# A change to a kernel

A Trainium2 kernel in raw Bass. Each change is traced through the code before it is run; then its result is given, and at the end why.

## The inputs

From the reference program:

~~~python
D_MODEL = 1024
BATCH = 1
SEQ = 1024
DEPTH = 2
DEC_BATCH = 8
DEC_SEQ = 1
PAST_LEN = 2048
PAGE_SIZE = 128
N_EVEN = (DEPTH + 1) // 2
N_ODD = DEPTH // 2
C_CONV = D_MODEL // 2
CONV_W = 3
H_FOX = 8
HD_FOX = (D_MODEL // 2) // H_FOX
D_FOX = H_FOX * HD_FOX
H_GLA = 4
DK_GLA = (D_MODEL // 2) // H_GLA
DV_GLA = D_MODEL // H_GLA
GATE_RANK = 16
GLA_TAU = 16.0
GLA_CHUNK = 64
D_FF = 4 * D_MODEL
Q_BLOCK = 128
EPS = 1e-6
kernel_name = "hybrid_conv_fox_gla_decoder_step"
~~~

The reference program's inputs, by name, type and shape:

~~~text
x_prompt: float32 [1, 1024, 1024]
x_sample: float32 [8, 1, 1024]
c_prompt: float32 [1, 1024]
c_sample: float32 [8, 1024]
cache_k: float32 [160, 1, 128, 8, 64]
cache_v: float32 [160, 1, 128, 8, 64]
cache_logf: float32 [160, 1, 128, 8]
page_table: int32 [8, 16]
state_conv: float32 [8, 1, 2, 512]
state_gla: float32 [8, 1, 4, 128, 256]
g_mix: float32 [2, 1024]
g_ffn: float32 [2, 1024]
w_ada: float32 [2, 1024, 6144]
b_ada: float32 [2, 6144]
w_in_even: float32 [1, 1024, 3080]
b_f: float32 [1, 8]
g_q: float32 [1, 64]
g_k: float32 [1, 64]
w_conv: float32 [1, 3, 512]
w_out_even: float32 [1, 1024, 1024]
w_in_odd: float32 [1, 1024, 3088]
w_gk: float32 [1, 16, 512]
b_gk: float32 [1, 512]
g_o: float32 [1, 256]
w_out_odd: float32 [1, 1024, 1024]
w_ff1: float32 [2, 1024, 4096]
w_ff2: float32 [2, 4096, 1024]
~~~

## The kernel

This version passes the check below. Parts that the changes do not touch are left out, as marked.

~~~python
from contextlib import ExitStack
import concourse.bass as bass
from concourse import mybir
F32 = mybir.dt.float32
F32R = mybir.dt.float32r
BF16 = mybir.dt.bfloat16
I32 = mybir.dt.int32
U32 = mybir.dt.uint32
ALU = mybir.AluOpType
ACT = mybir.ActivationFunctionType
X = mybir.AxisListType.X
ds = bass.ds
P = 128
D = 1024
KT = D // P
SEQ = 1024
NB = SEQ // P
NS = 8
T = NS + SEQ
CH = T // 3
NC = NS + 1
# ... lines 22 to 24 left out
NG, DK, DV = 4, 128, 256
CHUNK = 64
TAU = 16.0
# ... lines 28 to 30 left out
class V:
    def __init__(self, c, g=0, L=0):
        self.c, self.g, self.L = c, g, L
        self.v = c + g * L if L else c
    def plus(self, n):
        return V(self.c + n, self.g, self.L)
    def times(self, m):
        return V(self.c * m, self.g, self.L * m)
    @property
    def half(self):
        assert self.L % 2 == 0
        return V(self.c // 2, self.g, self.L // 2)
    @property
    def par(self):
        assert self.L % 2 == 0
        return self.c % 2
class Link:
    def __init__(self, eng, sem):
        self.eng, self.sem, self.n = eng, sem, V(0)
# ... lines 50 to 53 left out
def loop(eng, n, per, body, link=None, links=0, peel=0):
    for j in range(peel):
        body(V(j))
    n -= peel
    inner, body = body, lambda i: inner(i.plus(peel))
    full = n // per
    start = link.n if link else None
    if full > 1:
        with eng.Fori(0, full) as g:
            if link:
                link.n = V(start.c, g, per * links)
            for j in range(per):
                body(V(j, g, per))
            if link:
                assert link.n.c == start.c + per * links, (link.n.c - start.c, per)
        if link:
            link.n = V(start.c + full * per * links)
        done = full * per
    else:
        done = 0
    for j in range(done, n):
        body(V(j))
def build(nc, x_prompt, x_sample, c_prompt, c_sample, cache_k, cache_v, cache_logf, page_table, state_conv,
# ... lines 77 to 80 left out
    with ExitStack() as ctx:
        slab_start = (nc.sbuf_base + 31) // 32 * 32
        def at(name, shape, dt, offset):
            return nc.alloc_sbuf_tensor_at(name, shape, dt, offset=offset)
# ... lines 85 to 89 left out
        TILE = T * 4
        A0 = slab_start
        B0 = A0 + KT * TILE
        C0 = B0 + KT * TILE
# ... lines 94 to 96 left out
        def put(name, shape, dt=F32):
            o = top[0]
            top[0] += size(shape, dt)
            return at(name, shape, dt, o)
# ... lines 101 to 104 left out
        tmp = put("tmp", [P, 2, T])
        ident = put("ident", [P, P])
        ones = put("ones", [P, P])
        pairmask = put("pairmask", [P, P])
        eye8 = put("eye8", [P, 8, 8])
# ... lines 110 to 148 left out
        gob = put("gob", [P, DV])
        wgk = put("wgk", [P, NG * DK])
        bcum = put("bcum", [P, T])
        qe = put("qe", [P, T])
        ke = put("ke", [P, T])
        scanm = put("scanm", [P, SEQ])
        S = tmp[:, 0, 3 * DV:4 * DV]
        kdn = put("kdn", [P, 2, 2, P])
# ... lines 157 to 166 stand in the diff
        xT = at("xT", [P, KT, T], F32, A0)
        hh = at("hh", [P, KT, T], F32R, B0)
        hl = at("hl", [P, KT, T], F32R, C0)
        hid = [at(n, [P, 2, 2, T], F32R, F0 + i * 4 * TILE) for i, n in enumerate(("hid_hi", "hid_lo"))]
        ada = at("ada", [P, 4, KT, 512], F32, B0)
        xin = at("xin", [P, NB, D], F32, F0)
        vec1 = at("vec1", [P, P], F32, W0)
        vec2 = at("vec2", [16, P], F32, W0 + 512)
        c9 = at("c9", [NC, D], F32, W0 + 1024)
        c9e = at("c9e", [NC, D], F32, W0 + 1024 + 4096)
        xs = at("xs", [NS, D], F32, W0 + 1024 + 8192)
        sconv = at("sconv", [16, 512], F32, W0 + 1024 + 12288)
        scT = at("scT", [P, KT, NC], F32, W0 + 1024 + 12288 + 2048)
        modrow = at("modrow", [NC, 2, 512], F32, W0 + 16384)
# ... lines 181 to 186 stand in the diff
        ya = at("ya", [P, 4, T], F32, F0 + 16384)
        sq8 = at("sq8", [NS, 2, 512], F32, C0)
        crow = at("crow", [10, 512], F32, C0 + 8192)
        sqs = at("sqs", [P, 2, NB, NH * HD], F32, B0)
        qT = at("qT", [HD + 2, SEQ], F32, B0)
        kT = at("kT", [HD + 2, SEQ], F32, B0 + 4096)
        PT = at("PT", [P, NB * (NB + 1) // 2 * P], F32, B0 + 8192)
        rden = at("rden", [P, SEQ], F32, B0 + 26624)
        qbc = at("qbc", [P, 512], F32, B0 + 30720)
        mx8 = at("mx8", [P, 8], F32, B0 + 32768)
        small = at("small", [P, 32], F32, B0 + 32768 + 32)
# ... lines 198 to 200 left out
        LT = at("LT", [P, NH, P], F32, B0)
        TB = at("TB", [P, NH, P], F32, B0 + 4096)
        LN = at("LN", [8, NH, P], F32, B0 + 8192)
        ptot = at("ptot", [P, NH], F32, B0 + 12288)
# ... lines 205 to 216 stand in the diff
        def acc(par):
            return ps[:, 3 * par:3 * par + 3, 0:CH]
        def thirds(ap):
            return ap.rearrange("p (c n) -> p c n", c=3)
        def sem(name):
            return ctx.enter_context(nc.semaphore(name))
# ... lines 223 to 228 left out
        acc_done = sem("acc_done")
        acc_free = [sem("acc_free0"), sem("acc_free1")]
        passed = sem("passed")
# ... lines 232 to 243 left out
        sq_ready = sem("sq_ready")
# ... lines 245 to 251 left out
        x_spilled = sem("x_spilled")
# ... lines 253 to 304 left out
        gb_rs = sem("gb_rs")
        gb_out = sem("gb_out")
        g_stored = sem("g_stored")
# ... lines 308 to 324 stand in the diff
        wie = w_in_even[0].rearrange("(k p) n -> p k n", p=P)
        woe = w_out_even[0].rearrange("(k p) n -> p k n", p=P)
        wio = w_in_odd[0].rearrange("(k p) n -> p k n", p=P)
        woo = w_out_odd[0].rearrange("(k p) n -> p k n", p=P)
        E_IN, O_IN = w_in_even.shape[2], w_in_odd.shape[2]
        U_IN, U_OUT, U_MLP = [0, 97], [25, 122], [33, 130]
        T_NORM, T_IN, T_OUT, T_MLP = [0, 34, 195, 229], [1, 196], [26, 221], [35, 230]
# ... lines 332 to 339 left out
        def all_read(eng, t):
            eng.wait_ge(acc_free[0], (t + 1) // 2)
            eng.wait_ge(acc_free[1], t // 2)
        def done(t, nn):
            return t.plus(1 - nn).v
        @block.sync
        def _(sp):
# ... lines 347 to 372 left out
            def load_unit(u, src):
                if u.c >= 2 or u.L:
                    sp.wait_ge(w_split, u.plus(-1).v)
                sp.sem_inc(passed, 1)
                dst = stage[:, u.c % 2, :]
                if len(src.shape) == 3:
                    dst = dst.rearrange("p (k n) -> p k n", n=P)
                sp.dma_start(dst, src).then_inc(w_loaded[u.par], 16)
            def in_units(base, w, col, n, per=4):
                loop(sp, n, per, lambda i: load_unit(i.plus(base), w[:, :, ds(i.times(P).plus(col).v, P)]), peel=2)
            def mlp_units(l):
                base = U_MLP[l]
# ... lines 385 to 424 left out
            def load_pages(b):
                if b.c or b.L:
                    sp.wait_ge(k_used, b.times(8).v)
                sp.sem_inc(passed, 1)
                sp.dma_start(qbc[:, :], qstore[ds(b.v, 1), :].to_broadcast([P, 512])).then_inc(qbc_in, 16)
                for j in range(16):
# ... lines 431 to 435 left out
                    sp.sem_inc(passed, 1)
# ... lines 437 to 443 left out
            sp.wait_ge(x_spilled, 16)
            sp.wait_ge(y_ready, KT)
            sp.dma_start(xT[:, :, :], xstore.rearrange("p (k n) -> p k n", k=KT)).then_inc(x_back, 16)
            for i in (6, 7):
                load_unit(V(U_OUT[0] + i), woe[:, :, i * P:(i + 1) * P])
            mlp_units(0)
            sp.wait_ge(gate_cleared, 1)
            sp.dma_start(gob[:, :], g_o.to_broadcast([P, DV])).then_inc(gate_loaded, 16)
            sp.dma_start(wgk[P - 16:P, :], w_gk[0]).then_inc(gate_loaded, 16)
# ... lines 453 to 472 stand in the diff
                sp.dma_start(y_prompt[0, b * P:(b + 1) * P, :], ynat[:, b, :]).then_inc(outs, 16)
            sp.wait_ge(y_kept, NB + 1)
            sp.dma_start(y_sample.rearrange("b s d -> (b s) d"), ysn[:, :]).then_inc(outs, 16)
            sp.wait_ge(outs, 16 * (NB + 1))
            sp.wait_ge(gla_stored, 16 * NG)
# ... lines 478 to 495 left out
        def _(pool):
# ... lines 497 to 523 left out
            def split(u, used=None):
                if used is None and u.c >= 4:
                    used = V(used_at[u.c - 4])
                if used is not None:
                    pool.wait_ge(acc_done, used.v)
                pool.wait_ge(w_loaded[u.par], u.half.times(16).plus(16).v)
                pool.sem_inc(passed, 1)
# ... lines 531 to 536 left out
            for l in range(DEPTH):
# ... lines 538 to 543 left out
                if l == 0:
                    pool.wait_ge(prep_dve, 6)
                    def head(h):
# ... lines 547 to 550 left out
                        pool.sem_inc(passed, 1)
                        link(pool.tensor_copy(Psum[:, :], PT[:, 0:SEQ]))
                        for j in range(1, NB):
                            pool.wait_ge(a_p, n.plus(2 + sum(1 for q in key_pieces if 1 <= q[0] <= j)).v)
                            o = Psum[:, j * P:SEQ]
                            add = pool.tensor_tensor(o, o, PT[:, key_at[j]:key_at[j] + SEQ - j * P], ALU.add)
# ... lines 557 to 572 left out
                base, done = U_MLP[l], T_MLP[l] - 2 * l - 2
# ... lines 574 to 582 left out
        def _(pe):
            def turn(out, in_):
                k = in_.shape[0]
                return pe.transpose(out, in_, ident[0:k, 0:k])
# ... lines 587 to 598 left out
            def gemm(u, t):
                pe.wait_ge(w_split, u.plus(1).v)
                s = u.c % 4
                product(t, [(whi[:, s, k * P:(k + 1) * P], wlo[:, s, k * P:(k + 1) * P], hh[:, k, :], hl[:, k, :])
                            for k in range(KT)])
# ... lines 604 to 766 left out
            def head(h, odd):
                n = h.times(NP)
                first = not (h.c or h.L)
# ... lines 770 to 773 left out
                pe.sem_inc(passed, 1)
# ... lines 775 to 777 left out
                if not first:
                    pe.wait_ge(a_p, n.v)
                    pe.sem_inc(passed, 1)
# ... lines 781 to 785 left out
                for p, (i, c, lo, w) in enumerate(query_pieces):
                    if p >= 2:
                        pe.wait_ge(a_max, n.plus(p - 1).v)
                    pe.sem_inc(passed, 1)
# ... lines 790 to 800 left out
                pe.sem_inc(passed, 1)
# ... lines 802 to 807 left out
                def scores(p):
# ... lines 809 to 811 left out
                    pe.sem_inc(passed, 1)
# ... lines 813 to 819 left out
                pe.wait_ge(vp_ready, h.half.plus(1).v if h.L else h.c // 2 + 1)
                if not odd and not first:
                    pe.wait_ge(a_pair, h.half.v)
                for p, (j, c, lo, w) in enumerate(key_pieces):
# ... lines 824 to 826 left out
                    pe.sem_inc(passed, 1)
# ... lines 828 to 833 left out
                pe.sem_inc(passed, 1)
# ... lines 835 to 850 left out
            gemm_pair(V(U_IN[1]), V(T_IN[1]), h_ready, 2)
            loop(pe, 6, 4, lambda i: gemm(i.plus(U_IN[1] + 2), i.plus(T_IN[1] + 2)), peel=2)
            gemm(V(U_IN[1] + 8), V(T_IN[1] + 8))
            def values(i):
# ... lines 855 to 860 stand in the diff
                    last = pe.matmul(ps[:, c, 0:CH], wgh[:, :], tmp[:, 1, c * CH:(c + 1) * CH], start=True, stop=True)
                last.then_inc(g_pe, 1)
                pe.wait_ge(g_dve, h.times(6).plus(6).v)
                n = h.times(NB)
                first = not (h.c or h.L)
                def scores(b):
                    cols = slice(NS + b * P, NS + (b + 1) * P)
                    pe.matmul(ps[:, 0, 0:P], ke[:, cols], qe[:, cols], start=True, stop=True).then_inc(gb_a, 1)
                    turn(ps[:, 1, 0:P], bcum[:, cols]).then_inc(gb_a, 1)
                def turned(b):
                    m = n.plus(b)
                    pe.wait_ge(gb_out, m.plus(1).v)
                    if b or not first:
                        pe.wait_ge(g_trk, m.v)
                    pe.sem_inc(passed, 1)
                    for e in range(2):
                        last = turn(ps[:, 6, e * P:(e + 1) * P],
                                    tmp[:, 0, DV * (b % 2) + e * P:DV * (b % 2) + (e + 1) * P])
                    last.then_inc(g_tr, 1)
                scores(0)
                for b in range(NB):
                    m = n.plus(b)
                    pe.wait_ge(gb_scores, m.plus(1).v)
                    pe.wait_ge(gb_kd, m.plus(1).v)
# ... lines 885 to 890 stand in the diff
                    O = ps[:, 2 + b % 2, 0:DV]
                    pe.matmul(O, aT[:, b % 2, :], v, start=True, stop=False, skip_group_check=True)
                    state = h.times(2 * NB + 1).plus(2 * b + 1)
                    pe.matmul(ps[:, 4, 0:DV], kdn[:, b % 2, 0, :], v, start=True, stop=True).then_inc(gb_kv, 1)
                    pe.wait_ge(gb_state, state.v)
                    pe.matmul(ps[:, 5, 0:DV], kdn[:, b % 2, 1, :], v, start=True, stop=True).then_inc(gb_kv, 1)
                    for c in range(2):
                        half = slice(CHUNK * c, CHUNK * (c + 1))
                        if c:
                            if b:
                                turned(b - 1)
# ... lines 902 to 933 stand in the diff
            all_read(pe, T_MLP[1] + 160)
            for b in range(NB + 1):
                if b >= 2:
                    pe.wait_ge(y_kept, b - 1)
                for k in range(KT):
                    if b < NB:
                        last = turn(ps[:, 2 * (b % 2) + k // 4, (k % 4) * P:(k % 4 + 1) * P],
# ... lines 941 to 945 left out
        def _(act):
            link = Link(act, act_link)
            def rsqrt(out, in_, n, sem, read=None, read_count=None):
                if read is None:
                    link(act.activation(out, in_, ACT.Ln, bias=eps[0:out.shape[0], 0:1], scale=1.0 / n))
                else:
                    act.activation(out, in_, ACT.Ln, bias=eps[0:out.shape[0], 0:1], scale=1.0 / n).then_inc(read, 1)
                    act.wait_ge(read, read_count)
                act.activation(out, out, ACT.Exp, scale=-0.5).then_inc(sem, 1)
            def norm(n, last_tiles=None):
                l, w = n // 2, n % 2
                for k in range(KT):
                    if last_tiles is not None:
                        t = V(last_tiles + k)
                        act.wait_ge(acc_free[t.par], t.half.plus(1).v)
                    if k >= 3:
                        act.wait_ge(sq_added, (KT - 1) * n + k - 2)
                    act.activation(tmp[:, k % 2, :] if k else sqsum[:, :], xT[:, k, :], ACT.Square).then_inc(sq_ready, 1)
# ... lines 964 to 966 left out
                for k in range(KT):
                    act.wait_ge(norm_scaled, KT * n + k + 1)
                    link(act.activation(tmp[:, k % 2, NS:T], tmp[:, k % 2, NS:T], ACT.Identity,
                                        bias=modT[:, l, 24 * w + k, NS:NC], scale=gain[:, n, k, NS:NC]))
                    act.wait_ge(norm_affine, KT * n + k + 1)
                    act.activation(hh[:, k, :], tmp[:, k % 2, :], ACT.Copy).then_inc(norm_hi, 1)
            def token_tile(i, t, nn, keep):
                act.wait_ge(acc_done, done(t, nn))
                if i.c >= 2 or i.L:
                    act.wait_ge(nat_done, i.plus(-1).v)
                act.activation(thirds(tmp[:, i.c % 2, :]), acc(t.par), ACT.Copy).then_inc(tmp_full, 1)
                act.activation(keep, ps[:, 3 * t.par, 0:NS], ACT.Copy).then_inc(acc_free[t.par], 1)
            def mlp(l):
                t0, nn = T_MLP[l], 2 * l + 2
                def up(i, t):
                    for j in range(2):
                        q = i.times(2).plus(2 * NPAIR * l + j)
                        act.wait_ge(acc_done, done(t.plus(j), nn))
# ... lines 985 to 987 left out
                        act.activation(thirds(tmp[:, j, :]), acc(tt.par), ACT.Relu).then_inc(acc_free[tt.par], 1)
                        act.wait_ge(hid_squared, q.plus(1).v)
                        act.activation(hid[0][:, i.c % 2, j, :], tmp[:, j, :], ACT.Copy).then_inc(hid_hi_ready, 1)
# ... lines 991 to 993 left out
            act.activation(c9e[:, :], c9[:, :], ACT.Exp, scale=-1.0).then_inc(silu_pos, 1)
            for k in range(KT):
                act.wait_ge(xt_done, k + 1)
                act.activation(xT[:, k, NS:T].rearrange("p (a n) -> p a n", a=2),
                               ps[:, 2 + 2 * (k % 2):4 + 2 * (k % 2), :], ACT.Copy).then_inc(xt_kept, 1)
            act.wait_ge(xt_kept, KT)
            def modulation(i):
# ... lines 1001 to 1003 left out
                act.activation(modrow[:, i.c % 2, :], ps[0:NC, 6 + i.c % 2, :], ACT.Copy).then_inc(mod_rows, 1)
# ... lines 1005 to 1007 left out
            def residual_out(l):
                act.wait_ge(h_ready, KT * (2 * l + 1))
                act.dma_start(xstore.rearrange("p (k n) -> p k n", k=KT), xT[:, :, :]).then_inc(x_spilled, 16)
            residual_out(0)
            loop(act, 12, 2, lambda i: token_tile(i, i.plus(T_IN[0]), 1, sF[:, ds(i.v, 1), :].rearrange("p a n -> p (a n)")), peel=2)
            def conv(c):
                t = c.times(3).plus(T_IN[0] + 12)
                act.wait_ge(acc_done, done(t, 1))
                if c.c < 2 and not c.L:
                    act.wait_ge(nat_done, 12)
                else:
                    u = c.times(3).plus(T_IN[0] + 12 - 6 + 1)
                    act.wait_ge(acc_free[u.par], u.half.plus(1).v)
                act.activation(thirds(tmp[:, c.c % 2, :]), acc(t.par), ACT.Copy).then_inc(acc_free[t.par], 1)
# ... lines 1022 to 1032 left out
            act.activation(lft[:, :, :], lft[:, :, :], ACT.Ln, bias=1.0).then_inc(prep_act, 1)
            act.wait_ge(prep_dve, 4)
            rsqrt(rsq[:, :], rsq[:, :], HD, prep_act)
            def sequence(b):
                act.wait_ge(d_dve, b.times(6).plus(2 + 3).v)
                act.activation(PBx[:, :, :], PBx[:, :, :], ACT.Exp).then_inc(d_act, 1)
            def head(h, odd):
                n = h.times(NP)
                first = not (h.c or h.L)
# ... lines 1042 to 1045 left out
                act.activation(qT[:, :].rearrange("p (a n) -> p a n", a=2), ps[0:HD + 2, 4:6, :], ACT.Copy).then_inc(a_q, 1)
# ... lines 1047 to 1052 left out
                for p, (j, c, lo, w) in enumerate(key_pieces):
                    act.wait_ge(a_st, n.plus(p + 1).v)
                    o = key_at[j] + lo - j * P
                    act.activation(PT[:, o:o + w], ps[:, 4 + p % 2, 0:w], ACT.Exp).then_inc(a_p, 1)
                act.wait_ge(a_den, h.plus(1).v)
                if not odd and not first:
                    act.wait_ge(a_pair, h.half.v)
                act.activation(rden[rows, :].rearrange("p (a n) -> p a n", a=2), ps[rows, 0:2, :], ACT.Ln).then_inc(a_lnd, 1)
            def pair(p):
# ... lines 1062 to 1064 left out
                act.activation(rden[:, :], rden[:, :], ACT.Exp, scale=-1.0).then_inc(a_rden, 1)
# ... lines 1066 to 1069 left out
            for k in range(4):
                act.activation(hh[:, k, :], ya[:, k, :], ACT.Copy).then_inc(y_hi, 1)
            act.activation(hh[:, 4:8, 0:NS], ysam[:, :, :], ACT.Copy).then_inc(y_hi, 1)
            for c in range(4):
                act.activation(hh[:, 4 + c, NS:T].rearrange("p (b n) -> p b n", n=P), QK[:, 0, :, c * P:(c + 1) * P],
                               ACT.Copy).then_inc(y_hi, 1)
# ... lines 1076 to 1079 left out
            def query_or_key(i, k):
                t = i.plus(T_IN[1] + 4 * k)
                act.wait_ge(acc_done, done(t, 3))
                if not k and not i.c and not i.L:
                    act.wait_ge(x_spilled, 32)
                act.activation(qk1[:, ds(i.times(2).plus(k).v, 1), :].rearrange("p o (c n) -> p (o c) n", c=3),
                               acc(t.par), ACT.Copy).then_inc(acc_free[t.par], 1)
            for k in range(2):
                loop(act, 4, 2, lambda i: query_or_key(i, k), peel=2 if k == 0 else 0)
            loop(act, 8, 2, lambda i: token_tile(i.plus(13), i.plus(T_IN[1] + 8), 3,
                                                 vs_f[:, ds(i.v, 1), :].rearrange("p a n -> p (a n)")))
            t = V(T_IN[1] + 16)
# ... lines 1092 to 1097 stand in the diff
                link(act.activation(tmp[:, 0, :], tmp[:, 0, :], ACT.Exp))
                act.activation(tmp[:, 0, :], tmp[:, 0, :], ACT.Ln, bias=1.0).then_inc(g_act, 1)
# ... lines 1100 to 1105 stand in the diff
                act.wait_ge(g_dve, g.plus(5).v)
                act.activation(tmp[:, 0, NS:T], tmp[:, 0, NS:T], ACT.Exp, scale=1.0 / TAU).then_inc(g_act, 1)
                first = not (h.c or h.L)
                def keys(b):
                    m = h.times(NB).plus(b)
                    act.wait_ge(gb_a, m.times(2).plus(2).v)
                    if b >= 2 or not first:
# ... lines 1113 to 1161 stand in the diff
            tt, stt = dve.tensor_tensor, dve.scalar_tensor_tensor
            def add_square(n, k):
                dve.wait_ge(sq_ready, KT * n + k + 1)
                tt(sqsum[:, :], sqsum[:, :], tmp[:, k % 2, :], ALU.add).then_inc(sq_added, 1)
                dve.wait_ge(sq_added, (KT - 1) * n + k)
            def norm(n):
# ... lines 1168 to 1171 left out
                def low(k):
                    dve.wait_ge(norm_hi, KT * n + k + 1)
                    tt(hl[:, k, :], tmp[:, k % 2, :], hh[:, k, :].bitcast(F32), ALU.subtract).then_inc(h_ready, 1)
                for k in range(KT):
                    if k >= 2:
                        dve.wait_ge(h_ready, KT * n + k - 1)
                    tt(tmp[:, k % 2, :], xT[:, k, :], rstd[:, :], ALU.mult).then_inc(norm_scaled, 1)
# ... lines 1179 to 1188 left out
            def residual(t, nn, f, l, comp):
                dve.wait_ge(acc_done, done(t, nn))
# ... lines 1191 to 1197 left out
                stt(out=x2, in0=ps[:, s + 1:s + 3, 0:CH], scalar=modT[:, l, m, NS:NC], in1=x2,
                    op0=ALU.mult, op1=ALU.add).then_inc(acc_free[t.par], 1)
                dve.wait_ge(acc_free[t.par], t.half.plus(1).v)
# ... lines 1201 to 1206 left out
            def mlp(l):
                t0, nn = T_MLP[l], 2 * l + 2
                def up(i, t):
                    for j in range(2):
                        q = i.times(2).plus(2 * NPAIR * l + j)
                        tj = t.plus(j)
                        dve.wait_ge(acc_free[tj.par], tj.half.plus(1).v)
                        tt(tmp[:, j, :], tmp[:, j, :], tmp[:, j, :], ALU.mult).then_inc(hid_squared, 1)
# ... lines 1215 to 1241 left out
            def modulation(i):
                dve.wait_ge(mod_turned, i.plus(1).v)
                n = i.times(4).v
                tt(modA[:, ds(n, 4), :], ps[:, 4 + i.c % 2, 0:4 * NC].rearrange("p (f c) -> p f c", f=4),
                   vecT[:, ds(n, 4)].unsqueeze(2).to_broadcast([P, 4, NC]), ALU.add).then_inc(ada_kept, 1)
# ... lines 1247 to 1340 left out
            def sequence_scores(b):
# ... lines 1342 to 1352 left out
                dve.tensor_reduce(mx8[:, :], sc[:, :, :].rearrange("p g h -> p h g"), X, ALU.max).then_inc(d_dve, 1)
                dve.wait_ge(d_pe, b.times(4).plus(2 + 1).v)
                link(dve.tensor_reduce(small[0:8, 0:1], ps[0:8, 7, 0:P], X, ALU.max))
                dve.tensor_scalar(small[0:8, 8:16], ident[0:8, 0:8], small[0:8, 0:1], None, ALU.mult).then_inc(d_dve, 1)
# ... lines 1357 to 1360 left out
            def sequence_sums(b):
                dve.wait_ge(d_act, b.plus(1).v)
                dve.tensor_reduce(small[:, 16:24], PBx[:, :, :].rearrange("p g h -> p h g"), X, ALU.add).then_inc(d_dve, 1)
# ... lines 1364 to 1373 left out
            def head(h):
                n = h.times(NP)
                first = not (h.c or h.L)
# ... lines 1377 to 1384 left out
                for p, (i, c, lo, w) in enumerate(query_pieces):
                    dve.wait_ge(a_s, n.plus(p + 1).v)
                    dve.tensor_reduce(peaks[:, i, c:c + 1], ps[:, 4 + p % 2, 0:w], X, ALU.max).then_inc(a_max, 1)
# ... lines 1388 to 1421 left out
            dve.memset(kdn[:, :, :, :], 0.0)
            dve.memset(wgk[:, :], 0.0).then_inc(gate_cleared, 1)
            link(dve.memset(scanm[:, :], 1.0))
# ... lines 1425 to 1444 stand in the diff
                dve.wait_ge(g_act, h.times(4).plus(2).v)
                stt(out=qe[:, NS:T], in0=qh[:, NS:T], scalar=DK ** -0.5, in1=tmp[:, 0, NS:T], op0=ALU.mult, op1=ALU.mult
                    ).then_inc(g_dve, 1)
                dve.wait_ge(g_act, h.times(4).plus(3).v)
                link(tt(ke[:, NS:T], kh[:, NS:T], tmp[:, 0, NS:T], ALU.mult))
# ... lines 1450 to 1457 stand in the diff
                dve.memset(S[:, :], 0.0).then_inc(gb_state, 1)
                def masked(b):
# ... lines 1460 to 1464 left out
                def scaled(b):
                    m = h.times(NB).plus(b)
                    dve.wait_ge(gb_rs, m.plus(1).v)
                    if b >= 2:
# ... lines 1469 to 1474 stand in the diff
                    if b + 1 < NB:
# ... lines 1476 to 1530 stand in the diff
                tt(hl[:, k, :], qk1[:, k, :], hh[:, k, :].bitcast(F32), ALU.subtract).then_inc(y_ready, 1)
            out_proj(1)
# ... lines 1533 to 1562 left out
~~~

## The check

Each version is built for the chip and then run in the instruction-level simulator with its race detector on. The run must end, and the outputs must be finite and agree with the reference within bounds. A version can fail by a data race, a semaphore race, a deadlock, NaN or inf, wrong values, a read of memory that it has not written, or a refusal by the build. The simulator fills memory that was never written with NaN and refuses most reads of bytes that still belong to an earlier tile.

## Change 1, to the kernel above

~~~diff
--- before.py
+++ after.py
@@ -157,10 +157,8 @@
         aT = put("aT", [P, 2, P])
         wgh = put("wgh", [P, P])
         dec = put("dec", [P, 16])
-        dec_s = put("dec_s", [P, NG, NS])
-        qks = put("qks", [P, 8, NS])
+        dec_s = put("dec_s", [P, NS])
         vs_f = put("vs_f", [P, 8, NS])
-        rs_f = put("rs_f", [P, 8, NS])
         ss1 = put("ss1", [P, 2, 2])
         ss8 = put("ss8", [NS, NG])
         assert top[0] <= nc.sbuf_usable_end, top[0] - nc.sbuf_usable_end
@@ -181,6 +179,7 @@
         rstd = at("rstd", [P, T], F32, F0)
         sqsum = at("sqsum", [P, T], F32, F0 + TILE)
         qstore = nc.dram_tensor("qstore", (NS, 512), F32, kind="Internal").ap()
+        rstore = nc.dram_tensor("rstore", (P, KT * T), F32, kind="Internal").ap()
         xstore = nc.dram_tensor("xstore", (P, KT * T), F32, kind="Internal").ap()
         QK = at("QK", [P, 2, NB, NH * HD], F32, A0)
         Vn = at("Vn", [P, NB, NH * HD], F32, F0)
@@ -205,12 +204,13 @@
         pages = at("pages", [P, 8, 2, 512], F32, C0)
         qk1 = at("qk1", [P, KT, T], F32, A0)
         Vo = at("Vo", [P, NB, D], F32, F0)
-        sst = at("sst", [P, NS, DV], F32, B0)
-        sout = at("sout", [P, NS, DV], F32, B0 + 8192)
-        kmask = at("kmask", [NS, NS, P], F32, B0 + 16384)
-        qmask = at("qmask", [P, NS, NS], F32, B0 + 20480)
-        kvnat = at("kvnat", [NS, NG * DK + D], F32, B0 + 20736)
-        osn = at("osn", [NS, D], F32, B0 + 26880)
+        rT = at("rT", [P, KT, T], F32, B0)
+        sst = at("sst", [P, NS, DV], F32, C0)
+        sout = at("sout", [P, NS, DV], F32, C0 + 8192)
+        kmask = at("kmask", [NS, NS, P], F32, C0 + 16384)
+        qmask = at("qmask", [P, NS, NS], F32, C0 + 20480)
+        kvnat = at("kvnat", [NS, NG * DK + D], F32, C0 + 20736)
+        osn = at("osn", [NS, D], F32, C0 + 26880)
         ynat = at("ynat", [P, NB, D], F32, F0)
         ysn = at("ysn", [NS, D], F32, B0)
         ps = ctx.enter_context(nc.psum_tensor("ps", [P, 8, 512], F32))
@@ -308,17 +308,23 @@
         gate_cleared = sem("gate_cleared")
         gate_loaded = sem("gate_loaded")
         r_exp = sem("r_exp")
-        r_done = sem("r_done")
-        s_act = sem("s_act")
-        s_ss = sem("s_ss")
+        r_stored = [sem("r_stored0"), sem("r_stored1")]
+        r_in = sem("r_in")
+        s_in = sem("s_in")
+        s_turned = sem("s_turned")
+        s_kv = sem("s_kv")
+        s_masks = sem("s_masks")
+        s_outer = sem("s_outer")
+        s_new = sem("s_new")
         s_out = sem("s_out")
+        s_added = sem("s_added")
+        s_squares = sem("s_squares")
+        s_rs = sem("s_rs")
+        s_scaled = sem("s_scaled")
         gla_stored = sem("gla_stored")
         y_s = sem("y_s")
         g_tr = sem("g_tr")
         g_trk = sem("g_trk")
-        s_in = sem("s_in")
-        s_pe = sem("s_pe")
-        s_dve = sem("s_dve")
         y_turned = sem("y_turned")
         y_kept = sem("y_kept")
         block = ctx.enter_context(nc.Block())
@@ -453,20 +459,23 @@
             in_units(U_IN[1], wio, 0, 16)
             load_unit(V(U_IN[1] + 16), wio[:, :, O_IN - P:O_IN])
             in_units(U_IN[1] + 17, wio, 2048, 8)
-            sp.wait_ge(x_spilled, 32)
+            for i in range(6):
+                load_unit(V(U_OUT[1] + i), woo[:, :, i * P:(i + 1) * P])
+            for i in range(2):
+                sp.wait_ge(r_stored[i], 16 * KT // 2)
+            all_read(sp, T_IN[1] + 25)
+            sp.dma_start(rT[:, :, :], rstore.rearrange("p (k n) -> p k n", k=KT)).then_inc(r_in, 16)
             for h in range(NG):
                 if h:
-                    sp.wait_ge(s_dve, 10 * h)
-                else:
-                    all_read(sp, T_IN[1] + 25)
+                    sp.wait_ge(s_new, NS * h)
                 sp.dma_start(sst[:, :, :], state_gla[:, 0, h].rearrange("b k v -> k b v")).then_inc(s_in, 16)
-                sp.wait_ge(s_dve, 10 * h + 10)
+                sp.wait_ge(s_new, NS * (h + 1))
                 sp.dma_start(gla_sample[:, 0, h].rearrange("b k v -> k b v"), sout[:, :, :]).then_inc(gla_stored, 16)
-            load_unit(V(U_OUT[1]), woo[:, :, 0:P])
-            load_unit(V(U_OUT[1] + 1), woo[:, :, P:2 * P])
+            sp.wait_ge(x_spilled, 32)
             sp.wait_ge(y_ready, 2 * KT)
             sp.dma_start(xT[:, :, :], xstore.rearrange("p (k n) -> p k n", k=KT)).then_inc(x_back, 16)
-            in_units(U_OUT[1] + 2, woo, 256, 6)
+            for i in (6, 7):
+                load_unit(V(U_OUT[1] + i), woo[:, :, i * P:(i + 1) * P])
             mlp_units(1)
             for b in range(NB):
                 sp.wait_ge(y_kept, b + 1)
@@ -855,6 +864,13 @@
                 gemm(i.plus(U_IN[1] + 9), i.plus(T_IN[1] + 9))
                 to_tokens(i.plus(13))
             loop(pe, 8, 4, values)
+            loop(pe, 8, 4, lambda i: gemm(i.plus(U_IN[1] + 17), i.plus(T_IN[1] + 17)))
+            all_read(pe, T_IN[1] + 25)
+            for i in range(12):
+                last = turn(ps[0:NS, i // 4, (i % 4) * P:(i % 4 + 1) * P],
+                            qk1[:, 2 * i + 1, 0:NS] if i < 4 else vs_f[:, i - 4, :])
+            last.then_inc(s_turned, 1)
+            pe.wait_ge(s_kv, 1)
             def gla_head(h):
                 pe.wait_ge(g_dve, h.times(6).plus(1).v)
                 for c in range(3):
@@ -885,6 +901,13 @@
                     pe.sem_inc(passed, 1)
                     if b + 1 < NB:
                         scores(b + 1)
+                    if b == 0:
+                        pe.wait_ge(s_masks, h.plus(1).v)
+                    if b or not first:
+                        pe.wait_ge(s_added, h.times(NS).plus(b).v)
+                    pe.sem_inc(passed, 1)
+                    pe.matmul(ps[:, 7, 0:DV], kmask[:, b, :], kvnat[:, ds(h.times(DV).plus(NG * DK).v, DV)],
+                              start=True, stop=True).then_inc(s_outer, 1)
                     v = Vo[:, b, ds(h.times(DV).v, DV)]
                     if b >= 2 or not first:
                         pe.wait_ge(gb_out, m.plus(-1).v)
@@ -902,32 +925,16 @@
                             pe.wait_ge(gb_state, state.plus(1).v)
                         pe.matmul(O[half, :], qe[:, NS + b * P + CHUNK * c:NS + b * P + CHUNK * (c + 1)], S[:, :],
                                   start=False, stop=(c == 1), skip_group_check=True).then_inc(gb_inter, 1)
+                    pe.wait_ge(s_new, h.times(NS).plus(b + 1).v)
+                    pe.sem_inc(passed, 1)
+                    pe.matmul(ps[0:NS, 7, DV:2 * DV], qmask[:, b, :], sout[:, b, :], start=True, stop=True
+                              ).then_inc(s_out, 1)
                 turned(NB - 1)
-            all_read(pe, T_IN[1] + 17)
             loop(pe, NG, 1, gla_head, peel=1)
-            loop(pe, 8, 4, lambda i: gemm(i.plus(U_IN[1] + 17), i.plus(T_IN[1] + 17)))
-            all_read(pe, T_IN[1] + 25)
-            for i in range(12):
-                last = turn(ps[0:NS, i // 4, (i % 4) * P:(i % 4 + 1) * P], qks[:, 4 + i, :] if i < 4 else vs_f[:, i - 4, :])
-            last.then_inc(s_pe, 1)
-            for h in range(NG):
-                pe.wait_ge(s_dve, 1 + 10 * h + 1)
-                for b in range(NS):
-                    def outer(b):
-                        pe.matmul(ps[:, 3 + b % 2, 0:DV], kmask[:, b, :], kvnat[:, 512 + h * DV:512 + (h + 1) * DV],
-                                  start=True, stop=True).then_inc(s_pe, 1)
-                    if b == 0:
-                        outer(0)
-                        outer(1)
-                    pe.wait_ge(s_dve, 1 + 10 * h + 1 + b + 1)
-                    pe.matmul(ps[0:NS, 5, 0:DV], qmask[:, b, :], sout[:, b, :], start=(b == 0), stop=(b == NS - 1)
-                              ).then_inc(s_out, 1)
-                    if b + 2 < NS:
-                        outer(b + 2)
-            pe.wait_ge(s_dve, 42)
+            pe.wait_ge(s_scaled, 1)
             for k in range(KT):
                 last = turn(ps[:, 6, NS * k:NS * (k + 1)], osn[:, k * P:(k + 1) * P])
-            last.then_inc(s_pe, 1)
+            last.then_inc(s_turned, 1)
             out_proj(1)
             norm(3)
             mlp(1)
@@ -1092,6 +1099,18 @@
             act.wait_ge(acc_done, done(t, 3))
             act.wait_ge(nat_done, 21)
             act.activation(thirds(tmp[:, 1, :]), acc(t.par), ACT.Copy).then_inc(acc_free[t.par], 1)
+            def gate(f):
+                t = f.plus(T_IN[1] + 17)
+                act.wait_ge(acc_done, done(t, 3))
+                if f.c >= 2 or f.L:
+                    act.wait_ge(r_stored[f.par], f.half.times(16).v)
+                r = (qe, ke)[f.c % 2][:, :]
+                link(act.activation(thirds(r), acc(t.par), ACT.Exp, scale=-1.0))
+                link(act.activation(r, r, ACT.Ln, bias=1.0))
+                act.activation(r, r, ACT.Exp, scale=-1.0).then_inc(r_exp, 1)
+                act.wait_ge(acc_free[t.par], t.half.plus(1).v)
+                act.dma_start(rstore[:, ds(f.times(T).v, T)], r).then_inc(r_stored[f.par], 16)
+            loop(act, KT, 2, gate, link, 2, peel=2)
             def gla_head(h):
                 g = h.times(6)
                 act.wait_ge(g_dve, g.plus(2).v)
@@ -1100,6 +1119,7 @@
                 act.wait_ge(g_dve, g.plus(3).v)
                 act.activation(dec[:, :], bcum[:, NS:T].rearrange("p (c r) -> p c r", r=CHUNK)[:, :, CHUNK - 1], ACT.Exp,
                                scale=1.0 / TAU)
+                act.activation(dec_s[:, :], dec_s[:, :], ACT.Exp, scale=1.0 / TAU)
                 act.activation(tmp[:, 0, NS:T], bcum[:, NS:T], ACT.Exp, scale=1.0 / TAU).then_inc(g_act, 1)
                 act.wait_ge(g_dve, g.plus(4).v)
                 act.activation(tmp[:, 0, NS:T], bcum[:, NS:T], ACT.Exp, scale=-1.0 / TAU).then_inc(g_act, 1)
@@ -1113,49 +1133,29 @@
                         act.wait_ge(gb_kv, m.times(2).plus(-2).v)
                     act.activation(kdn[0:CHUNK, b % 2, 0, :], ps[0:CHUNK, 1, 0:P], ACT.Copy)
                     act.activation(kdn[CHUNK:P, b % 2, 1, :], ps[CHUNK:P, 1, 0:P], ACT.Copy).then_inc(gb_kd, 1)
-                def kept(b):
-                    act.wait_ge(g_tr, h.times(NB).plus(b + 1).v)
-                    act.activation(qk1[:, ds(h.times(2).v, 2), NS + b * P:NS + (b + 1) * P],
-                                   ps[:, 6, 0:2 * P].rearrange("p (e n) -> p e n", e=2), ACT.Copy).then_inc(g_trk, 1)
                 keys(0)
                 for b in range(NB):
                     m = h.times(NB).plus(b)
                     if b + 1 < NB:
                         keys(b + 1)
-                    if b:
-                        kept(b - 1)
                     act.wait_ge(gb_inter, m.times(2).plus(2).v)
                     if b >= 2 or not first:
                         act.wait_ge(gb_out, m.plus(-1).v)
                     link(act.activation(tmp[:, 0, 2 * DV:3 * DV], ps[:, 2 + b % 2, 0:DV], ACT.Square,
                                         accum_out=ss1[:, b % 2, 0:1]))
                     rsqrt(ss1[:, b % 2, 1:2], ss1[:, b % 2, 0:1], DV, gb_rs)
-                kept(NB - 1)
                 act.wait_ge(gb_state, h.times(2 * NB + 1).plus(2 * NB + 1).v)
                 act.dma_start(gla_prompt[0, 0, ds(h.v, 1)].rearrange("o k v -> (o k) v"), S[:, :]).then_inc(g_stored, 16)
             loop(act, NG, 1, gla_head, link, 1 + 2 * NB, peel=1)
-            def gate(f):
-                t = f.plus(T_IN[1] + 17)
-                act.wait_ge(acc_done, done(t, 3))
-                if f.c >= 2 or f.L:
-                    act.wait_ge(r_done, f.plus(-1).v)
-                r = tmp[:, f.c % 2, :]
-                link(act.activation(thirds(r), acc(t.par), ACT.Exp, scale=-1.0))
-                link(act.activation(r, r, ACT.Ln, bias=1.0))
-                act.activation(r, r, ACT.Exp, scale=-1.0).then_inc(r_exp, 1)
+            act.wait_ge(s_squares, 1)
+            rsqrt(ss8[:, :], ss8[:, :], DV, s_rs)
+            act.wait_ge(y_s, 1)
+            act.wait_ge(gla_stored, 16 * NG)
             act.wait_ge(g_stored, 16 * NG)
-            loop(act, KT, 2, gate, link, 2, peel=2)
-            act.activation(dec_s[:, :, :], dec_s[:, :, :], ACT.Exp, scale=1.0 / TAU).then_inc(s_act, 1)
-            act.wait_ge(s_ss, 1)
-            rsqrt(ss8[:, :], ss8[:, :], DV, s_act)
-            act.wait_ge(y_s, 1)
-            act.wait_ge(r_done, KT)
-            act.wait_ge(gla_stored, 16 * NG)
             for k in range(KT):
                 act.activation(hh[:, k, :], qk1[:, k, :], ACT.Copy).then_inc(y_hi, 1)
             norm(3, T_OUT[1])
             mlp(1)
-            act.wait_ge(g_stored, 16 * NG)
         @block.vector
         def _(dve):
             link = Link(dve, dve_link)
@@ -1425,20 +1425,33 @@
             link(dve.memset(scanm[:, :].rearrange("p (c r) -> p c r", r=CHUNK)[:, :, 0:1], 0.0))
             norm(2)
             loop(dve, 8, 2, lambda i: token_tile(i.plus(13), Vo[:, :, ds(i.times(P).v, P)]))
+            def gate(f):
+                t = f.plus(T_IN[1] + 17)
+                r = (qe, ke)[f.c % 2][:, :]
+                dve.wait_ge(r_exp, f.plus(1).v)
+                tt(thirds(r), thirds(r), acc(t.par), ALU.mult).then_inc(acc_free[t.par], 1)
+            loop(dve, KT, 2, gate)
+            all_read(dve, T_IN[1] + 25)
+            dve.wait_ge(s_turned, 1)
+            dve.tensor_copy(kvnat[:, :], ps[0:NS, 0:3, :].rearrange("p a n -> p (a n)")).then_inc(s_kv, 1)
+            dve.wait_ge(s_kv, 1)
+            link(dve.memset(osn[:, :], 0.0))
+            for i in range(2):
+                dve.wait_ge(r_stored[i], 16 * KT // 2)
             def gla_head(h):
                 g = h.times(6)
-                hc = h.v
                 z = ke
                 if h.c or h.L:
                     dve.wait_ge(g_stored, h.times(16).v)
                     dve.wait_ge(g_tr, h.times(NB).v)
+                    dve.wait_ge(s_new, h.times(NS).v)
                 dve.tensor_copy(wgh[:, :], wgk[:, ds(h.times(DK).v, DK)]).then_inc(g_dve, 1)
                 dve.wait_ge(g_pe, h.plus(1).v)
                 link(dve.tensor_scalar(thirds(z[:, :]), ps[:, 0:3, 0:CH], vecT[:, ds(h.plus(140).v, 1)], None, ALU.add))
                 stt(out=tmp[:, 0, :], in0=z[:, :], scalar=-1.0, in1=z[:, :], op0=ALU.mult, op1=ALU.min).then_inc(g_dve, 1)
                 dve.wait_ge(g_act, h.times(4).plus(1).v)
                 link(stt(out=z[:, :], in0=z[:, :], scalar=0.0, in1=tmp[:, 0, :], op0=ALU.min, op1=ALU.subtract))
-                dve.tensor_copy(dec_s[:, ds(hc, 1), :].rearrange("p o n -> p (o n)"), z[:, 0:NS])
+                dve.tensor_copy(dec_s[:, :], z[:, 0:NS])
                 dve.tensor_tensor_scan(bcum[:, NS:T], scanm[:, :], z[:, NS:T], 0.0, ALU.mult, ALU.add).then_inc(g_dve, 1)
                 qh = qk1[:, ds(h.times(2).v, 1), :].rearrange("p o n -> p (o n)")
                 kh = qk1[:, ds(h.times(2).plus(1).v, 1), :].rearrange("p o n -> p (o n)")
@@ -1450,8 +1463,10 @@
                 bc = bcum[:, NS:T].rearrange("p (c r) -> p c r", r=CHUNK)
                 tt(tmp[:, 0, NS:T].rearrange("p (c r) -> p c r", r=CHUNK),
                    bc[:, :, CHUNK - 1:CHUNK].to_broadcast([P, SEQ // CHUNK, CHUNK]), bc, ALU.subtract).then_inc(g_dve, 1)
-                dve.tensor_copy(qks[:, ds(hc, 1), :].rearrange("p o n -> p (o n)"), qh[:, 0:NS])
-                dve.tensor_copy(qks[:, ds(h.plus(4).v, 1), :].rearrange("p o n -> p (o n)"), kh[:, 0:NS])
+                tt(kmask[:, :, :], kvnat[:, ds(h.times(DK).v, DK)].unsqueeze(1).to_broadcast([NS, NS, DK]),
+                   ident[0:NS, 0:NS].unsqueeze(2).to_broadcast([NS, NS, DK]), ALU.mult)
+                stt(out=qmask[:, :, :], in0=qh[:, 0:NS].unsqueeze(1).to_broadcast([P, NS, NS]), scalar=DK ** -0.5,
+                    in1=eye8[:, :, :], op0=ALU.mult, op1=ALU.mult).then_inc(s_masks, 1)
                 dve.wait_ge(g_act, h.times(4).plus(4).v)
                 tt(bcum[:, NS:T], kh[:, NS:T], tmp[:, 0, NS:T], ALU.mult).then_inc(g_dve, 1)
                 dve.wait_ge(g_dve, g.plus(6).v)
@@ -1469,6 +1484,24 @@
                         dve.wait_ge(g_tr, m.plus(-1).v)
                     stt(out=tmp[:, 0, DV * (b % 2):DV * (b % 2 + 1)], in0=ps[:, 2 + b % 2, 0:DV],
                         scalar=ss1[:, b % 2, 1:2], in1=gob[:, :], op0=ALU.mult, op1=ALU.mult).then_inc(gb_out, 1)
+                def kept(b):
+                    dve.wait_ge(g_tr, h.times(NB).plus(b + 1).v)
+                    o = (slice(None), ds(h.times(2).v, 2), slice(NS + b * P, NS + (b + 1) * P))
+                    tt(qk1[o], ps[:, 6, 0:2 * P].rearrange("p (e n) -> p e n", e=2), rT[o], ALU.mult).then_inc(g_trk, 1)
+                def sample_state(b):
+                    n = h.times(NS).plus(b + 1)
+                    dve.wait_ge(s_outer, n.v)
+                    stt(out=sout[:, b, :], in0=sst[:, b, :], scalar=dec_s[:, b:b + 1], in1=ps[:, 7, 0:DV],
+                        op0=ALU.mult, op1=ALU.add).then_inc(s_new, 1)
+                def sample_output(b):
+                    n = h.times(NS).plus(b + 1)
+                    dve.wait_ge(s_out, n.v)
+                    o = osn[:, ds(h.times(DV).v, DV)]
+                    tt(o, o, ps[0:NS, 7, DV:2 * DV], ALU.add).then_inc(s_added, 1)
+                    dve.wait_ge(s_added, n.v)
+                dve.wait_ge(s_in, h.times(16).plus(16).v)
+                if h.c or h.L:
+                    dve.wait_ge(gla_stored, h.times(16).v)
                 masked(0)
                 for b in range(NB):
                     m = h.times(NB).plus(b)
@@ -1476,55 +1509,31 @@
                         masked(b + 1)
                     if b:
                         scaled(b - 1)
+                    sample_state(b)
                     for c in range(2):
                         dve.wait_ge(gb_kv, m.times(2).plus(c + 1).v)
                         dve.wait_ge(gb_inter, m.times(2).plus(c + 1).v)
                         dve.wait_ge(gb_state, h.times(2 * NB + 1).plus(2 * b + c + 1).v)
                         stt(out=S[:, :], in0=S[:, :], scalar=dec[:, 2 * b + c:2 * b + c + 1], in1=ps[:, 4 + c, 0:DV],
                             op0=ALU.mult, op1=ALU.add).then_inc(gb_state, 1)
+                    if b:
+                        kept(b - 1)
+                    sample_output(b)
                 scaled(NB - 1)
+                kept(NB - 1)
             dve.wait_ge(gate_loaded, 32)
+            dve.wait_ge(r_in, 16)
             loop(dve, NG, 1, gla_head, link, 3, peel=1)
-            def gate(f):
-                t = f.plus(T_IN[1] + 17)
-                r = tmp[:, f.c % 2, :]
-                dve.wait_ge(r_exp, f.plus(1).v)
-                tt(thirds(r), thirds(r), acc(t.par), ALU.mult).then_inc(acc_free[t.par], 1)
-                dve.wait_ge(acc_free[t.par], t.half.plus(1).v)
-                dve.tensor_copy(rs_f[:, ds(f.v, 1), :].rearrange("p o n -> p (o n)"), r[:, 0:NS])
-                o = qk1[:, ds(f.v, 1), NS:T].rearrange("p o n -> p (o n)")
-                tt(o, o, r[:, NS:T], ALU.mult).then_inc(r_done, 1)
             dve.wait_ge(g_trk, NG * NB)
-            loop(dve, KT, 2, gate)
-            dve.wait_ge(s_pe, 1)
-            dve.tensor_copy(kvnat[:, :], ps[0:NS, 0:3, :].rearrange("p a n -> p (a n)")).then_inc(s_dve, 1)
-            dve.wait_ge(s_dve, 1)
-            dve.wait_ge(s_act, 1)
-            for h in range(NG):
-                base = 1 + 10 * h
-                tt(kmask[:, :, :], kvnat[:, h * DK:(h + 1) * DK].unsqueeze(1).to_broadcast([NS, NS, DK]),
-                   ident[0:NS, 0:NS].unsqueeze(2).to_broadcast([NS, NS, DK]), ALU.mult)
-                stt(out=qmask[:, :, :], in0=qks[:, h, :].unsqueeze(1).to_broadcast([P, NS, NS]), scalar=DK ** -0.5,
-                    in1=eye8[:, :, :], op0=ALU.mult, op1=ALU.mult).then_inc(s_dve, 1)
-                dve.wait_ge(s_in, 16 * (h + 1))
-                if h:
-                    dve.wait_ge(gla_stored, 16 * h)
-                for b in range(NS):
-                    dve.wait_ge(s_pe, 1 + 8 * h + b + 1)
-                    stt(out=sout[:, b, :], in0=sst[:, b, :], scalar=dec_s[:, h, b:b + 1], in1=ps[:, 3 + b % 2, 0:DV],
-                        op0=ALU.mult, op1=ALU.add).then_inc(s_dve, 1)
-                dve.wait_ge(s_out, 8 * (h + 1))
-                dve.tensor_copy(osn[:, h * DV:(h + 1) * DV], ps[0:NS, 5, 0:DV]).then_inc(s_dve, 1)
-            dve.wait_ge(s_dve, 41)
             sq = kmask[:, :, :].rearrange("p a n -> p (a n)")
             link(tt(sq, osn[:, :], osn[:, :], ALU.mult))
-            dve.tensor_reduce(ss8[:, :], sq.rearrange("p (h v) -> p h v", v=DV), X, ALU.add).then_inc(s_ss, 1)
-            dve.wait_ge(s_act, 2)
+            dve.tensor_reduce(ss8[:, :], sq.rearrange("p (h v) -> p h v", v=DV), X, ALU.add).then_inc(s_squares, 1)
+            dve.wait_ge(s_rs, 1)
             o3 = osn[:, :].rearrange("p (h v) -> p h v", v=DV)
             link(tt(o3, o3, ss8[:, :].unsqueeze(2).to_broadcast([NS, NG, DV]), ALU.mult))
-            tt(o3, o3, gob[0:NS, :].unsqueeze(1).to_broadcast([NS, NG, DV]), ALU.mult).then_inc(s_dve, 1)
-            dve.wait_ge(s_pe, 34)
-            tt(qk1[:, :, 0:NS], ps[:, 6, 0:NS * KT].rearrange("p (k n) -> p k n", k=KT), rs_f[:, :, :], ALU.mult
+            tt(o3, o3, gob[0:NS, :].unsqueeze(1).to_broadcast([NS, NG, DV]), ALU.mult).then_inc(s_scaled, 1)
+            dve.wait_ge(s_turned, 2)
+            tt(qk1[:, :, 0:NS], ps[:, 6, 0:NS * KT].rearrange("p (k n) -> p k n", k=KT), rT[:, :, 0:NS], ALU.mult
                ).then_inc(y_s, 1)
             for k in range(KT):
                 dve.wait_ge(y_hi, KT + 1 + k + 1)
~~~

### Trace

1. Hunks in order.
 - SBUF puts: `dec_s` becomes `[P, NS]`; `qks` and `rs_f` go.
 - DRAM `rstore` is added.
 - `rT` is placed at B0; `sst`, `sout`, `kmask`, `qmask`, `kvnat`, `osn` move from B0 to C0.
 - Semaphores are renamed and added, a net seven more.
 - sync: six output units load early, then `rT`, then four states; `x_spilled` is waited later.
 - pe: gate gemms and the k/v turn move before the GLA heads; sample matmuls in bank 7 join each block.
 - act: `gate` uses `qe`/`ke` and stores to DRAM; `dec_s` is exponentiated per head; `kept` leaves.
 - vector: `gate`, `kvnat`, masks, `kept`, `sample_state`, `sample_output` move before or into `gla_head`.

2. Space. Is anything over the end? `put` shrinks by 96+256+256 bytes per partition. `TILE` is 1032*4 = 4128, so each of B0 and C0 spans 33024. `rT` is 8*4128 = 33024, an exact fit. In C0: `sout` ends at 16384, `kmask` at 20480, `qmask` at 20736, `kvnat` (1536*4) at 26880, `osn` at 30976. All fit, without overlap.

3. B0/C0 also hold `hh`/`hl`. Are they still being read? `rT` and `sst` load after `all_read(sp, T_IN[1] + 25)`, that is t=221: acc_free 111 and 110, tiles 0 to 220, and 220 is the last gate tile (213+7). Each acc_free follows a read of the finished tile, so its gemm has ended. `kvnat` and the `osn` memset follow the same wait on vector. At the end, act rewrites `hh` after `y_s`, which follows the last `rT` read, and after `gla_stored` 64; vector writes `hl` only after `y_hi`. Covered.

4. `gate`, f=0: t=213, par 1, half 106. Act makes three chained activations in `qe`, the first two linked, and raises r_exp to 1. Vector waits 1, multiplies by acc(1) in place, and raises acc_free[1] to 107; act waits 107 and stores under r_stored[0]. f=2 waits r_stored[0] >= 16, f=3 r_stored[1] >= 16, f=7 waits 48 of r_stored[1]. One DMA is in flight per semaphore, as the Trainium skill's DMA page asks when it says a semaphore should serve one in-flight slot. Each ends at 64 = `16 * KT // 2`. The loop has two links per trip, matching `link, 2`; with peel 2, half and par work with L=2. Vector's copy of the loop has no links.

5. Are `qe`/`ke` free when the heads start? Vector waits both r_stored at 64 before `z = ke` is written. Sync waits both before reading `rstore`. Vector waits `r_in` 16 before `kept` can read `rT`. The low-rank row in `tmp[:, 1, :]` is no longer disturbed by gate.

6. Can the early loads lock? `load_unit` for 127 waits w_split >= 126, so units through 125; `split(125)` depends on unit 121, whose tile is 220, before the heads. The `used_at` list is not printed, but the visible rule `u.c - 4` gives this. Unit 128 needs split 126, hence unit 122 used in out_proj; the loads for i=6,7 come after `x_back` is issued, so out_proj can start. No cycle.

7. Turn of k and v. i<4 uses `qk1[:, 2i+1, 0:NS]`, keys as act's `query_or_key` lays them; i>=4 uses `vs_f[:, 0..7]`. Both were written by act before acc_free rose. Banks 0 to 2 fill 3*512 columns; `kvnat` is 1536 wide. PE waits s_kv before reusing bank 0.

8. `dec_s`: the copy stands before the scan that raises g_dve to 6h+3; does act see it finished? The Trainium skill calls the Vector queue strict FIFO and says a next op does not start until the pipe empties, so the later completion covers the copy. Act's exp precedes the activation raising g_act to 4h+2, which vector waits. The next head overwrites `dec_s` after s_new h*8, also vector's own last reads.

9. Masks. `kmask` is `[8,8,128]`, from `kvnat[:, ds(h*128,128)]`; `qmask` uses q columns 0:NS, which `kept` never touches (it starts at NS). `s_masks` rises on the second write and PE waits h+1. Next-head overwrite: vector had waited every s_outer and s_out of the previous head.

10. Bank 7. Outer b waits s_added >= 8h+b, so the previous read of columns 256:512 is over. Vector reads 0:256 and raises s_new to 8h+b+1; PE waits exactly that before writing `ps[0:NS, 7, DV:2*DV]`. Vector reads after s_out. PE and vector therefore never meet in bank 7. Both matmuls are start and stop at once, so clearing written-bits loses no partial sum. The eight outputs are added into zeroed `osn`, with row b alone nonzero, and `wait_ge(s_added, n.v)` separates the adds.

11. Deadlock walk, first head. b=0: PE issues scores(1) and outer(0), with no s_added wait. Vector runs masked(1), sample_state(0) on s_outer 1, then S updates on gb_kv and gb_inter. PE gets gb_state 2 for c=1, then s_new 1, and issues s_out 1; vector adds, s_added 1.
 b=3: PE issues scores(4), waits s_added 3 (end of vector's b=2), outer(3); needs gb_out 2, from scaled(1) in vector's b=2. turned(2) needs gb_out 3, from scaled(2) in vector's b=3 before sample_state, and g_trk 2, from kept(1) in vector's b=2. kept(2) needs g_tr 3, just given. scaled(2) needs gb_rs 3, from act's b=2, which no longer waits on g_tr.
 b=7: vector finishes sample_output(7), scaled(7), kept(7); PE's turned(7) needs gb_out 8 and g_trk 7, both reached. The omitted waits in `masked` cannot be judged, but their engine order is unchanged.

12. Head turnover. Vector h=1 waits g_stored 16, g_tr 8 and s_new 8, then later s_in 32 and gla_stored 16. Sync waits s_new 8, stores `sout`, then loads the next `sst`. No state is overwritten before its store or last read. Last head: s_new 32 releases the final store, gla_stored 64.

13. `kept`: `[P,2,128]` from bank 6 times `rT` tiles 2h and 2h+1. Gate tile f belongs to channels f*128, and head h owns 256 channels, so they match. One PSUM input, one SBUF input: legal. `sample_state` has the same form with a `[P,1]` fp32 scalar.

14. Links per head: act 1+2*8 = 17, vector 3, both as declared. Tail: s_squares, s_rs, s_scaled and s_turned 2 chain one way. Removed `s_dve`, `s_pe`, `s_act` and `r_done` waits have no printed remainder. `qk1` is reloaded by `x_back` only after y_ready 16.

15. Weighing: no fault survives. The riskiest new access is bank 7, shared by two matmuls and two vector reads per block; `pe.wait_ge(s_new, h.times(NS).plus(b + 1).v)` and the s_added wait close it. Next is `rT` over `hh`, closed by `all_read(sp, T_IN[1] + 25)`. The forecast is a pass, with remaining doubt in the unprinted lines.

Verdict before the run: it passes the check (chance of passing: 84 in 100).

### Result

The version passed the check.

## Why change 1 passed

A near version failed with a data race:

~~~text
RaceCondition: Single-core race (core 0)
WRITE(tmp_52) without proper synchronization with prior op READ(tmp_52) that updates g_stored to 64, but this WRITE only waited on g_stored >= 48. The prior op is SDMA packets on HWDGE queue of Activation (qActDynamicHW) engines 0,1,2,3,4,5,6,7,8,9,10,11,12,13,14,15 (#13 on engine 0).
[cut]
~~~

From that version to this one:

~~~diff
--- before.py
+++ after.py
@@ -1152,9 +1152,9 @@
             act.wait_ge(y_s, 1)
             act.wait_ge(gla_stored, 16 * NG)
+            act.wait_ge(g_stored, 16 * NG)
             for k in range(KT):
                 act.activation(hh[:, k, :], qk1[:, k, :], ACT.Copy).then_inc(y_hi, 1)
             norm(3, T_OUT[1])
             mlp(1)
-            act.wait_ge(g_stored, 16 * NG)
         @block.vector
         def _(dve):
~~~

The easiest place to break was the last store of `S`. `S` is `tmp[:, 0, 3 * DV:4 * DV]`, and the fourth head's `act.dma_start(gla_prompt[...], S[:, :])` raises `g_stored` from 48 to 64 only when its data has landed. Earlier heads are covered: vector waits `g_stored` at 16, 32 and 48 before reusing `tmp`. Nothing in the head loop waits for 64.

In the old kernel, `act.wait_ge(g_stored, 16 * NG)` stood before the gate loop, which wrote `tmp`. This change takes gate out of `tmp`, and puts the wait before the `hh` copies, hence before `norm(3, T_OUT[1])` writes `tmp`.

The near version held it only after `mlp(1)`. Its message fits: a write of `tmp_52` had waited 48 while a read updating `g_stored` to 64 was open, on the Activation queue. The writer is not named; likely it is the `ACT.Square` of `norm(3)` at k=2, which covers `tmp[:, 0, :]`, though out-projection lines are left out.

Deciding rule, from the message and the skill's DMA page: compute may overwrite a DMA's source only once the DMA is known complete, here by its full completion count; issuing it from act does not order act's later compute after it. The remaining sample chain holds as steps 9 to 12 trace it.

On a chip. No chip run of this version is shown, and a pass in the simulator leaves that open.

The trace in hindsight. The forecast was right. Steps 10 to 12 close bank 7 and the head turnover, but step 12 follows `g_stored` only to 16 and no step treats the moved 64 wait, the riskiest line.

Step 8: "a next op does not start until the pipe empties" is false as a general rule; the Trainium skill's Vector page says one that is not held starts earlier, and calls the drain no data-visibility fence.

Step 5: "no longer disturbed by gate" misleads, since the old gate loop wrote `tmp[:, 1, :]` only after all heads had read the row.

Step 6 leaned on the unprinted `used_at` list and step 11 on the left-out part of `masked`; the pass settles both for the simulator.

To carry over. When a change moves work off a buffer, find the next writer of that buffer and check that the wait for the last outstanding DMA read, here the final count of `g_stored`, still comes before it.
